# A change to a kernel

A Trainium2 kernel in raw Bass. Each change is traced through the code before it is run; then its result is given, and at the end why.

## The inputs

From the reference program:

~~~python
D_MODEL = 1024
BATCH = 1
SEQ = 512
DEPTH = 1
GRID_W = 64
CTX_LEN = 256
MIX_WIDTH = D_MODEL
POOL_WIDTH = MIX_WIDTH // 2
N_POOL_GROUPS = 4
POOL_GROUP_DIM = POOL_WIDTH // N_POOL_GROUPS
POOL_WINDOWS = (2, 4, 8, 16)
ATTN_WIDTH = MIX_WIDTH - POOL_WIDTH
N_HEADS = 8
HEAD_DIM = ATTN_WIDTH // N_HEADS
NA_KH = 8
NA_KW = 16
NA_QB = 16
NA_KB = 32
NA_NCB = GRID_W // NA_QB
D_FF = 4 * D_MODEL
N_MOD = 6
EPS = 1e-6
N_MEM = 256
MLA_HEADS = 4
QK_NOPE = 128
QK_ROPE = 64
QK_HEAD = QK_NOPE + QK_ROPE
V_HEAD = 128
Q_LORA = 384
KV_LORA = 256
ROPE_THETA = 10000.0
Q_BLOCK = 128
HG_HEADS = 4
HG_DK = 128
HG_DV = 128
HG_CHUNK = 64
MEM_HEADS = 4
MEM_HEAD_DIM = 128
MLA_WIDTH = MLA_HEADS * V_HEAD
HG_KWIDTH = HG_HEADS * HG_DK
HG_WIDTH = HG_HEADS * HG_DV
MEM_WIDTH = MEM_HEADS * MEM_HEAD_DIM
MIX_WIDTH_2 = MLA_WIDTH + HG_WIDTH + MEM_WIDTH
D_FF_2 = -(-8 * D_MODEL // (3 * 256)) * 256
IN_WIDTH = Q_LORA + KV_LORA + QK_ROPE + 2 * HG_KWIDTH + 2 * HG_WIDTH + MEM_WIDTH
def setup_inputs(seed=0):
    out = dict(first_inputs(seed))
    for name, value in second_inputs(seed + 1).items():
        if name != "x":
            out[name + "_2"] = value
    return out
def setup_inputs(seed=0):
    import zlib
    import numpy as np
    out = dict(_drawn_inputs(seed))
    spreads = {}
    factors = {'rpb': 8.0,
     'q_a_norm_2': 3.98,
     'mla_q_norm_2': 4.108,
     'mla_k_norm_2': 4.073,
     'hg_lb_logits_2': 8.0,
     'hg_out_norm_2': 4.307,
     'mem_q_norm_2': 3.57,
     'mla_out_norm_2': 3.622,
     'mem_out_norm_2': 3.83,
     'norm_ffn_2': 2.766}
    for name, (base, spread) in spreads.items():
        noise = np.random.default_rng([zlib.crc32(name.encode()), seed]).standard_normal(out[name].shape)
        drawn = base * np.exp(spread * noise) if base else spread * noise
        out[name] = __import__('jax').numpy.asarray(drawn.astype(out[name].dtype))
    for name, factor in factors.items():
        out[name] = (out[name] * factor).astype(out[name].dtype)
    return out
~~~

## The kernel

This version passes the check below. Parts that the changes do not touch are left out, as marked.

~~~python
import itertools
from collections import namedtuple
import numpy as np
import concourse.bass as bass
from concourse import mybir
F32 = mybir.dt.float32
F32R = mybir.dt.float32r
U8 = mybir.dt.uint8
I32 = mybir.dt.int32
ALU = mybir.AluOpType
ACT = mybir.ActivationFunctionType
AX = mybir.AxisListType.X
EPS = 1e-6
NEG = -1e30
NRAW = 4
NHL = 3
CB = 8
# ... lines 18 to 20 left out
    at = 0
# ... lines 22 to 30 left out
O_ID, O_PERM, O_NA, O_CAUSAL, O_INVF, NCST = 0, 128, 256, 1024, 1152, 1153
WIDE = {"w_in": (12, 16), "w_mem_kv_2": (4, 8), "w_in_2": (14, 18), "w_ukv_2": (4, 8)}
HALF = {"w_mlp_out": 16, "w_down_2": 11, "w_out_2": 4}
def plan_weights():
    plan = []
    def tile(name, m, ks, raw=False):
        plan.extend((name, k, m, raw) for k in ks)
    def wide(name, m0, ks):
        plan.extend((name, k, m0 + j, False) for k in ks for j in range(4))
    def group(tiles, ks):
        plan.extend((name, k, m, False) for k in ks for name, m in tiles)
    late = iter([(sec, k) for sec in range(2, 6) for k in range(8)])
    def mod_rows():
        sec, k = next(late)
        plan.extend(("w_mod", k, 8 * sec + j, True) for j in range(8))
# ... lines 46 to 61 stand in the diff
        tile("w_out", m, range(8))
    group([("w_mem_kv_2", m) for m in range(4)], range(8))
    wide("w_mem_kv_2", 4, range(8))
    for half in range(2):
        if half == 0:
            group([("w_mlp_in", m) for m in range(4)], range(8))
        for m in range(4 if half == 0 else 0, 16):
            tile("w_mlp_in", 16 * half + m, range(8))
        for m in range(8):
            if half == 0:
                mod_rows()
# ... lines 73 to 89 left out
    for half in range(2):
# ... lines 91 to 103 left out
def _wide(name, m):
    lo, hi = WIDE.get(name, (0, 0))
# ... lines 106 to 108 left out
    for at, b in enumerate(PLAN):
# ... lines 110 to 115 left out
    for at, b in enumerate(PLAN):
# ... lines 117 to 124 left out
PLACE, SPLIT, COUNT, RAISED, ROWS = _tables()
SPLIT_AT = list(SPLIT)
def done(name, k, m):
    return COUNT[PLACE[name, k, m]]
# ... lines 129 to 132 left out
def reach(name, k, m, chunks=NHL):
    n, c = number(name, k, m), PLACE[name, k, m] // CB
    return sum(SPLIT_AT[i] < c + NRAW for i in range(min(n + chunks, len(SPLIT))))
class Queue:
    def __init__(self, engine):
        self.engine, self.met = engine, {}
    def wait_ge(self, sem, value):
        if value > self.met.get(sem.name, 0):
            self.engine.wait_ge(sem, value)
            self.met[sem.name] = value
SIGNALS = (
    "raw0 raw1 raw2 raw3 vec_in xq0_in xq1_in ident_in ctx_in cst_in pool_in xn_in bias0_in bias1_in vo_in mem_in "
# ... lines 145 to 151 stand in the diff
    "scores biased top expd recip scaled turned turned_sb weighed attended "
    "mix y y_sq m_sq k_mem v_mem post xt_sum "
    "mk_sq mk_n relu relu_sq y_half y_full lb_v lb_a "
    "post2 add2_v add2_g f_raw sig gate kk q_raw q_silu qk masks angle trig vt_a vt_v "
    "r0_mm r0_cp r0_px r0_v r0_ex r0_a r0_g r1_mm r1_cp r1_px r1_v r1_ex r1_a r1_g "
    "mq mq_sq mq_n gg om_n gg_silu gg_n "
    "lat qp qp_sq qp_g kg k_sq kg_g rope_mm rope qn qn_sq q_n kn kn_sq k_n col col_sb vl_mm vl_a vl_v "
    "mix2_hi mix2 part x2_s x2 ga silu_g gm gu x_out"
).split()
Signals = namedtuple("Signals", SIGNALS)
def before(**stages):
# ... lines 163 to 170 stand in the diff
REST = before(h1=4, hc=4, hm=4, h2=4)
LO = before(b=32, h3=8, lat=5, ml=4, h4=8, fb=22)
ROOTS = ("x ctx mem mix pre_mlp mk0 mk1 mk2 mk3 post_mlp h3 mq0 mq1 mq2 mq3 hg0 hg1 hg2 hg3 lq lk q0 q1 q2 q3 "
         "k0 k1 k2 k3 om ol ffn").split()
# ... lines 175 to 179 left out
def summed(name):
    return SUMMED.index(name) + 1
# ... lines 182 to 199 left out
    of, n = {}, 0
# ... lines 201 to 211 left out
    for half in range(2):
# ... lines 213 to 223 left out
    for half in range(2):
# ... lines 225 to 228 left out
BANK = _banks()
def build(nc, xt, xn, ctxt, memt, pos, wall, vec, cst, invc, hmask, rpbw, poolw, out):
    s = Signals(*[nc.alloc_semaphore(f"s_{n}") for n in SIGNALS])
    raw_in = (s.raw0, s.raw1, s.raw2, s.raw3)
    bias_in = (s.bias0_in, s.bias1_in)
    mask_in = (s.mask0_in, s.mask1_in)
    K = 1024
    base = 16512
    def at(name, offset, shape, dt=F32):
        return nc.alloc_sbuf_tensor_at(name, shape, dt, offset=base + offset)
    xT = at("xT", 0, [128, 8, 512])
    hH = at("hH", 16 * K, [128, 8, 512], F32R)
    hL = at("hL", 32 * K, [128, 8, 512], F32R)
    raw = [at("raw", (48 + 4 * i) * K, [128, CB * 128]) for i in range(NRAW)]
    wH = [at("wH", (64 + 4 * i) * K, [128, CB * 128], F32R) for i in range(NHL)]
    wL = [at("wL", (76 + 4 * i) * K, [128, CB * 128], F32R) for i in range(NHL)]
    tm = [at("tmp", (88 + 2 * i) * K, [128, 512]) for i in range(4)]
    rs = [at("rs", (96 + 2 * i) * K, [128, 512]) for i in range(2)]
    acc = [at("acc", (100 + 2 * i) * K, [128, 512]) for i in range(2)]
# ... lines 248 to 250 left out
    ones = at("ones", t0 + 5312, [128, 128])
    mod = at("mod", t0 + 5824, [128, 48, 2])
    coef = at("coef", t0 + 6208, [128, 5, 8])
# ... lines 254 to 256 left out
    R = t0 + 6656
# ... lines 258 to 261 left out
    hcH = at("hcH", R, [128, 8, 256], F32R)
    hcL = at("hcL", R + 8 * K, [128, 8, 256], F32R)
# ... lines 264 to 266 left out
    kT = at("kT", R + 32 * K, [128, 4, 512])
    kcT = at("kcT", R + 40 * K, [128, 4, 256])
    vO = at("vO", R + 44 * K, [128, 3, 512])
    vC = at("vC", R + 50 * K, [128, 2, 512])
# ... lines 271 to 277 stand in the diff
    bra = [at("bra", Q + 2880 * i, [128, 720]) for i in range(2)]
    bms = [at("bms", Q + 5760 + 3 * K * i, [128, 3, 256]) for i in range(2)]
    P1 = [at("P", Q + 11904 + 2 * K * i, [128, 512]) for i in range(3)]
    PT1 = [at("PTs", Q + 18048 + 2 * K * i, [128, 512]) for i in range(2)]
# ... lines 282 to 325 left out
    bank = [nc.alloc_psum_tensor(f"bank{i}", [128, 512], F32)[:, :] for i in range(8)]
    STAT = bank[7]
# ... lines 328 to 335 left out
    ident = cs[:, O_ID:O_ID + 128]
    perm = cs[:, O_PERM:O_PERM + 128]
    cc = vcs("cc")
# ... lines 339 to 353 left out
    def tensor_program():
        pe = Queue(nc.tensor)
        matmul, transpose = nc.tensor.matmul, nc.tensor.transpose
        freed = [None] * 8
        def claim(b):
            if freed[b]:
                pe.wait_ge(*freed[b])
            return bank[b]
        def weights(name, k, m, width=1):
# ... lines 363 to 365 left out
            lo, hi = p % CB * 128, (p % CB + width) * 128
# ... lines 367 to 371 left out
        def tile(name, m, ks, outs, part=None):
            for n, k in enumerate(ks):
                if part is not None and n not in part:
                    continue
                w_h, w_l, raise_ = weights(name, k, m)
                for o, x in outs:
                    x_h, x_l, sem, value = x(k)
                    pe.wait_ge(sem, value)
                    mm = products(o, w_h, w_l, x_h, x_l, n == 0, n == len(ks) - 1)
                if raise_:
                    mm.then_inc(s.product, 1)
        def group(tiles, ks, x, outs, beside=None):
            for n, k in enumerate(ks):
                x_h, x_l, sem, value = x(k)
                pe.wait_ge(sem, value)
                for (name, m), o in zip(tiles, outs):
                    w_h, w_l, raise_ = weights(name, k, m)
                    mm = products(o, w_h, w_l, x_h, x_l, n == 0, n == len(ks) - 1)
                    if raise_:
                        mm.then_inc(s.product, 1)
                if beside is not None:
                    beside(k)
        def rows(name, m0, ks, tokens, outs, beside=None):
            for n, k in enumerate(ks):
                w_h, w_l, raise_ = weights(name, k, m0, 4)
                for x, o in zip(tokens, outs):
# ... lines 398 to 401 left out
                    mm = matmul(o, x_l, w_h, start=False, stop=n == len(ks) - 1)
                if raise_:
                    mm.then_inc(s.product, 1)
                if beside is not None:
                    beside(k)
        def statistic(name, parts, n=512):
            o = claim(7)
            for i, (sq, lo, hi) in enumerate(parts):
                mm = matmul(o[:, 0:n], ones[lo:hi, :], sq, start=i == 0, stop=i == len(parts) - 1)
            mm.then_inc(s.summed, 1)
            freed[7] = s.root, logged(name)
        def scores(a, i, parts):
            o = claim(a.sc(i))
            for lhsT, rhs, c0, c1, first, last in parts:
                mm = matmul(o[:, c0:c1], lhsT, rhs, start=first, stop=last)
            mm.then_inc(s.scores, 1)
            freed[a.sc(i)] = s.expd, a.base + i + 1
        def turn(a, i):
            o = claim(a.pt(i))
            pe.wait_ge(s.scaled, a.base + i + 1)
            for c in range(0, a.w(i), 128):
                mm = transpose(o[:, c:c + 128], a.P[i % 3][:, c:c + 128], ident)
            mm.then_inc(s.turned, 1)
            freed[a.pt(i)] = s.turned_sb, a.base + i + 1
        def weigh(a, i, o, values):
            pe.wait_ge(s.turned_sb, a.base + i + 1)
            for n, v in enumerate(values):
                mm = matmul(o, v, a.PT[i % 2][:, 128 * n:128 * n + 128], start=n == 0, stop=n == len(values) - 1)
# ... lines 430 to 448 stand in the diff
            o = claim(7)
            pe.wait_ge(s.mod_acc, 8 * (sec - 1))
            for j in range(8):
# ... lines 452 to 486 stand in the diff
            freed[b] = s.k, 2 * (m - 8) + 1
            freed[b2] = s.k, 2 * (m - 8) + 2
            g = m - 8
            o = claim(b3)
            pe.wait_ge(s.pooled, POOL_STEPS[g])
            pe.wait_ge(s.pool_in, 32)
# ... lines 493 to 499 stand in the diff
                    for i in range(n)]
        outs = [claim(i) for i in range(6)]
        rows("w_in", 12, range(8), tokens(hH, hL, X1, 4) + tokens(hcH, hcL, XC, 2), outs, first_values)
# ... lines 503 to 526 left out
        for i in range(near.n + 3):
            if i < near.n:
                near_scores(i)
            if 0 <= i - 2 < near.n:
# ... lines 531 to 537 stand in the diff
        group([("w_out", m) for m in range(4)], range(8), MX, [claim(BANK["w_out", m]) for m in range(4)])
        for m in range(4):
            freed[BANK["w_out", m]] = s.y_sq, m + 1
        for m in range(4, 8):
            tile("w_out", m, range(8), [(claim(BANK["w_out", m]), MX)])
            freed[BANK["w_out", m]] = s.y_sq, m + 1
            if m == 5:
                pe.wait_ge(s.add_v, ADD_V.m + 7)
                statistic("mem", [(acc[1][:, 0:256], 0, 128)], 256)
        def XM(k):
            return hmH[:, k, :], hmL[:, k, :], s.rest_g if k % 2 else s.rest_v, REST.hm + k // 2 + 1
        def mixer_statistic(k):
            if k == 1:
                pe.wait_ge(s.add_g, ADD_G.y + 7)
# ... lines 552 to 556 left out
        outs = [claim(BANK["mem_v", i]) for i in range(2)]
        sums = claim(7)
        def residual_sums(k):
            pe.wait_ge(s.sq, SQ.xt + k + 1)
            matmul(sums, ones[:, :], tm[2 + k % 2][:, :], start=k == 0, stop=k == 7).then_inc(s.xt_sum, 1)
        rows("w_mem_kv_2", 4, range(8), tokens(hmH, hmL, XM, 2), outs, residual_sums)
        freed[7] = s.root, logged("pre_mlp")
# ... lines 564 to 567 left out
        for half in range(2):
# ... lines 569 to 593 left out
        group(fs, range(8), X3, [claim(BANK[t]) for t in fs])
# ... lines 595 to 609 left out
        def recurrence(which):
            ee, aa, px = EE[which], AA[which], PX[which]
            for n, h in enumerate((which, which + 2)):
                mm0, cp0, g0, v0, a0 = 11 * n, 8 * n, 10 * n, 5 * n, 3 * n
                def level(j, lhs, rhs):
                    b = next(ring)
                    o = claim(b)
                    for c in range(4):
                        d = slice(128 * c, 128 * c + 128)
                        mm = matmul(o[:, d], lhs[:, d], rhs[:, d], start=True, stop=True)
# ... lines 620 to 637 left out
                for c in range(3):
                    mm = transpose(o[:, 128 * c:128 * c + 128], ek[:, 128 * c:128 * c + 128], ident)
# ... lines 640 to 647 left out
                for c in range(3):
                    d = slice(128 * c, 128 * c + 128)
                    mm = matmul(o[:, d], ek[:, d], vt[:, c, 128 * h:128 * h + 128], start=True, stop=True)
# ... lines 651 to 657 left out
                for c in range(4):
                    d = slice(128 * c, 128 * c + 128)
                    mm = matmul(o[:, d], vt[:, c, 128 * h:128 * h + 128], aa[:, d], start=True, stop=c == 0)
                    if c:
                        mm = matmul(o[:, d], px[:, 0, 128 * (c - 1):128 * c], eq[:, d], start=False, stop=True)
# ... lines 663 to 690 left out
        def value_rows(n):
            outs = [claim(BANK["vl", 2 * n + i]) for i in range(2)]
            for k in range(2):
# ... lines 694 to 696 left out
                for i, o in enumerate(outs):
                    t = slice(256 * n + 128 * i, 256 * n + 128 * i + 128)
                    mm = products(o, x_h[:, t], x_l[:, t], w_h, w_l, k == 0, k == 1)
# ... lines 700 to 710 left out
        def dense(d):
# ... lines 712 to 729 left out
            elif d < 30:
                j = d - 28
                if j == 0:
                    o = claim(7)
                    pe.wait_ge(s.root, rooted("lk"))
                    for i in range(4):
                        mm = matmul(o[:, i:i + 1], rs[0][0:1, 128 * i:128 * i + 128], ones[0:1, 0:1], start=True,
# ... lines 737 to 824 left out
        for half in range(2):
# ... lines 826 to 845 left out
    def scalar_program():
# ... lines 847 to 849 left out
        held = [None] * 4
        def ahead(name, k, m, chunks=NHL):
            nonlocal split_n
            while split_n < reach(name, k, m, chunks):
                i = split_n
                c = SPLIT_AT[i]
                n = sum(b is not None for b in PLAN[c * CB:c * CB + CB]) * 128
                act.wait_ge(raw_in[c % NRAW], 16 * (c // NRAW + 1))
                if i >= NHL:
                    act.wait_ge(s.product, chunk_done(i - NHL))
                activation(wH[i % NHL][:, 0:n], raw[c % NRAW][:, 0:n], ACT.Copy).then_inc(s.w_hi, 1)
                split_n += 1
        def room(t):
            if held[t]:
                act.wait_ge(*held[t])
        def copy(dst, src, sem, scale=None):
            if scale is None:
                activation(dst, src, ACT.Copy).then_inc(sem, 1)
            else:
                activation(dst, src, ACT.Copy, scale=scale).then_inc(sem, 1)
        def root(name, features, dst, n=512, from_=None):
            if from_ is None:
                act.wait_ge(s.summed, summed(name))
            else:
                act.wait_ge(*from_)
            activation(dst[:, 0:n], STAT[:, 0:n], ACT.Ln, bias=eps[:, 0:1], scale=1.0 / features).then_inc(s.root, 1)
            act.wait_ge(s.root, logged(name))
            activation(dst[:, 0:n], dst[:, 0:n], ACT.Exp, scale=-0.5).then_inc(s.root, 1)
        def square(dst, src, sem):
            activation(dst, src, ACT.Square).then_inc(sem, 1)
        def exponent(a, i):
# ... lines 881 to 883 left out
            activation(a.P[i % 3][:, 0:w], bank[a.sc(i)][:, 0:w], ACT.Exp, bias=small[i % 6][:, 0:1], scale=a.scale,
# ... lines 885 to 888 left out
            act.wait_ge(s.weighed, max(a.base, g - 1))
            copy(a.PT[i % 2][:, 0:w], bank[a.pt(i)][:, 0:w], s.turned_sb)
        nc.scalar.dma_start(vecs[:, :], vec).then_inc(s.vec_in, 16)
# ... lines 892 to 926 stand in the diff
                room(t)
# ... lines 928 to 947 stand in the diff
                g = m - 8
                act.wait_ge(s.pool_mm, g + 1)
                copy(up[:, g, 0:512], bank[BANK["pool", g]], s.pool_y, vc("pool_scale", g))
        for k in range(8):
            ahead("w_in", k, 12)
        act.wait_ge(s.product, done("w_in", 7, 15))
# ... lines 954 to 956 left out
        def near_out(i):
# ... lines 958 to 962 left out
            activation(tm[0][:, :].rearrange("p (r c) -> p c r", c=64),
                       bank[near.o(i)].rearrange("p (c r) -> p c r", r=8), ACT.Copy).then_inc(s.attended, 1)
            act.wait_ge(s.attended, n + 1)
            copy(hH[:, 4 + n, :], tm[0][:, :], s.hi)
        act.wait_ge(s.rest_g, REST.hc + 4)
# ... lines 968 to 1033 left out
        for j in range(8):
            act.wait_ge(s.mult, MULT.h2 + j + 1)
            activation(hH[:, j, :], tm[j % 2][:, :], ACT.Identity, bias=mod[:, 24 + j, 0:1],
                       scale=coef[:, 3, j:j + 1]).then_inc(s.hi, 1)
# ... lines 1038 to 1053 left out
        for half in range(2):
# ... lines 1055 to 1354 left out
        for half in range(2):
# ... lines 1356 to 1369 left out
    def vector_program():
        dve = Queue(nc.vector)
        tt, ts, stt = nc.vector.tensor_tensor, nc.vector.tensor_scalar, nc.vector.scalar_tensor_tensor
        late_n = 0
        def rest(low, src, high, sem):
            tt(low, src, high.bitcast(F32), ALU.subtract).then_inc(sem, 1)
        def late_rows(n):
            nonlocal late_n
            for _ in range(n):
                k, c = late_n % 8, ROWS[16 + late_n]
                dve.wait_ge(raw_in[c % NRAW], 16 * (c // NRAW + 1))
                dve.wait_ge(s.silu_c, 1)
                ck = cc[:, 2 * k:2 * k + 1]
                if k == 0:
                    dve.wait_ge(s.mod_sum, late_n // 8)
                    ts(macc[:, :], raw[c % NRAW][:, :], ck, None, ALU.mult).then_inc(s.mod_acc, 1)
                else:
                    dve.wait_ge(s.mod_acc, late_n)
                    stt(out=macc[:, :], in0=raw[c % NRAW][:, :], scalar=ck, in1=macc[:, :], op0=ALU.mult,
                        op1=ALU.add).then_inc(s.mod_acc, 1)
                late_n += 1
        def late_vector(sec):
            dve.wait_ge(s.mod_sum, sec - 1)
            tt(mod[:, 8 * sec:8 * sec + 8, 0], STAT[:, 0:8], vcs("b_mod")[:, 8 * sec:8 * sec + 8],
               ALU.add).then_inc(s.mod_late, 1)
        def top(a, i):
            g, w = a.base + i, a.w(i)
            b, sm = bank[a.sc(i)], small[i % 6]
            nc.vector.tensor_reduce(sm[:, 0:1], b[:, 0:w], AX, ALU.max, negate=True).then_inc(
                s.biased if a.scale != 1.0 else s.top, 1)
        def normalize(a, i):
            g, w, sm = a.base + i, a.w(i), small[i % 6]
            dve.wait_ge(s.expd, g + 1)
            nc.vector.reciprocal(sm[:, 2:3], sm[:, 1:2]).then_inc(s.recip, 1)
            dve.wait_ge(s.recip, g + 1)
# ... lines 1405 to 1422 stand in the diff
                stt(out=coef[:, c, f0:f0 + 4], in0=mod[:, 8 + f0:12 + f0, c], scalar=1.0,
                    in1=vcs("g_pre_mix")[:, f0:f0 + 4], op0=ALU.add, op1=ALU.mult).then_inc(s.coef_a, 1)
        def first_norm(half):
            dve.wait_ge(s.coef_a, 2 * half + 2)
            for j in range(4 * half, 4 * half + 4):
                dve.wait_ge(s.x_scaled, j + 1)
                if j >= 2:
                    dve.wait_ge(s.rest_g if j % 2 else s.rest_v, REST.h1 + j // 2)
                t = tm[j % 2][:, :]
                ts(t, xq[:, j, :], coef[:, 0, j:j + 1], mod[:, j, 0:1], ALU.mult, ALU.add).then_inc(s.full, 1)
                if j % 2 == 0:
                    dve.wait_ge(s.hi, HI.h1 + j + 1)
                    dve.wait_ge(s.full, FULL.h1 + j + 1)
                    rest(hL[:, j, :], t, hH[:, j, :], s.rest_v)
        first_vectors(0)
        first_coefficients(0)
# ... lines 1439 to 1445 stand in the diff
        for j in range(1, 8):
            dve.wait_ge(s.sq, SQ.c + j + 1)
            if j > 1:
                dve.wait_ge(s.add_v, ADD_V.c + j - 1)
            tt(acc[1][:, 0:256], acc[1][:, 0:256], tm[2 + j % 2][:, 0:256], ALU.add).then_inc(s.add_v, 1)
        def window(g):
            w = (2, 4, 8, 16)[g]
            n = POOL_STEPS[g - 1] if g else 0
            src, length, step, i = up[:, g, :], 528, 1, 0
            dve.wait_ge(s.u, g + 1)
            dve.wait_ge(s.pad, 2)
            while step < w:
                o = pa[i % 2][:, 0:length - step]
                dve.wait_ge(s.pooled, n)
                tt(o, src[:, 0:length - step], src[:, step:length], ALU.add).then_inc(s.pooled, 1)
                src, length, step, i, n = pa[i % 2], length - step, 2 * step, i + 1, n + 1
            lo = w // 2
            dve.wait_ge(s.pooled, n)
            dve.wait_ge(s.pool_in, 32)
            tt(icn[:, g, :], src[:, 8 - lo:520 - lo], icn[:, g, :], ALU.mult).then_inc(s.pooled, 1)
            dve.wait_ge(s.pooled, n + 1)
            tt(icn[:, g, :], icn[:, g, :], up[:, g, 8:520], ALU.subtract).then_inc(s.pooled, 1)
        def context_norm(j0):
            def scale(j):
                dve.wait_ge(s.root, rooted("ctx"))
                if j >= 2:
                    dve.wait_ge(s.rest_g if j % 2 else s.rest_v, REST.hc + j // 2)
                tt(tm[j % 2][:, 0:256], xc[:, j, :], rs[1][:, 0:256], ALU.mult).then_inc(s.mult, 1)
            def shift(j):
                t = tm[j % 2][:, 0:256]
                dve.wait_ge(s.hi, HI.hc + j + 1)
                dve.wait_ge(s.mult, MULT.hc + j + 1)
                ts(t, t, coef[:, 1, j:j + 1], mod[:, j, 1:2], ALU.mult, ALU.add).then_inc(s.full, 1)
                if j % 2 == 0:
                    dve.wait_ge(s.full, FULL.hc + j + 1)
                    rest(hcL[:, j, :], t, hcH[:, j, :], s.rest_v)
            scale(j0)
            scale(j0 + 1)
# ... lines 1484 to 1500 stand in the diff
        nc.vector.tensor_copy(vC[:, 0, :], bank[4]).then_inc(s.v_v, 1)
        for i in range(near.n + 3):
            if i < near.n:
# ... lines 1504 to 1506 left out
                dve.wait_ge(s.bias, 3 * h + 3)
                tt(o, o, bms[h % 2][:, (0, 1, 1, 2)[nb], :], ALU.add).then_inc(s.biased, 1)
                dve.wait_ge(s.biased, i + 1)
# ... lines 1510 to 1518 stand in the diff
        stt(out=coef[:, 3, :], in0=mod[:, 32:40, 0], scalar=1.0, in1=vcs("g_pre_mlp"), op0=ALU.add,
            op1=ALU.mult).then_inc(s.coef_b, 1)
        for j in range(1, 8):
            dve.wait_ge(s.m_sq, j + 1)
            if j > 1:
                dve.wait_ge(s.add_v, ADD_V.m + j - 1)
            tt(acc[1][:, 0:256], acc[1][:, 0:256], tm[2 + j % 2][:, 0:256], ALU.add).then_inc(s.add_v, 1)
        dve.wait_ge(s.root, rooted("mem"))
        dve.wait_ge(s.mix, 8)
        for j in range(9):
            if j < 8:
                if j >= 2:
                    dve.wait_ge(s.rest_g if j % 2 else s.rest_v, REST.hm + j // 2)
                stt(out=tm[j % 2][:, 0:256], in0=xm[:, j, :], scalar=vc("norm_mem_2", j), in1=rs[0][:, 0:256],
                    op0=ALU.mult, op1=ALU.mult).then_inc(s.full, 1)
            if j and j % 2:
                dve.wait_ge(s.hi, HI.hm + j)
                dve.wait_ge(s.full, FULL.hm + j)
                rest(hmL[:, j - 1, :], tm[0][:, 0:256], hmH[:, j - 1, :], s.rest_v)
        dve.wait_ge(s.root, rooted("mix"))
        dve.wait_ge(s.coef_b, 2)
        dve.wait_ge(s.xn_in, 16)
        for j in range(8):
# ... lines 1542 to 1545 left out
            tt(xT[:, j, :], xT[:, j, :], y[:, j, :], ALU.add).then_inc(s.post, 1)
        dve.wait_ge(s.root, rooted("pre_mlp"))
        dve.wait_ge(s.rest_g, REST.hm + 4)
        for j in range(9):
            if j < 8:
                if j >= 2:
                    dve.wait_ge(s.rest_g if j % 2 else s.rest_v, REST.h2 + j // 2)
# ... lines 1553 to 1590 left out
        for half in range(2):
# ... lines 1592 to 1882 left out
        for half in range(2):
            for m in range(11 * half, 11 * half + 11):
                t = tm[m % 4][:, :]
                dve.wait_ge(s.product, done("w_gate_2", 7, m))
                if m >= 4:
                    dve.wait_ge(s.hi, HI.fb + m - 3)
                elif m >= 2:
                    dve.wait_ge(s.add_g, ADD_G.x2 + 10)
                tt(t, bank[BANK["w_gate_2", m]], rsx[:, :], ALU.mult).then_inc(s.ga, 1)
                dve.wait_ge(s.gm, m + 1)
                dve.wait_ge(s.product, done("w_up_2", 7, m))
                tt(t, t, bank[BANK["w_up_2", m]], ALU.mult).then_inc(s.gu, 1)
                dve.wait_ge(s.hi, HI.fb + m + 1)
                dve.wait_ge(s.gu, m + 1)
                rest(bl[m % 11], t, bh[m % 11], s.lo)
            for m in range(8):
                dve.wait_ge(s.product, done("w_down_2", 11 * half + 10, m))
                tt(xT[:, m, :], xT[:, m, :], bank[BANK["w_down_2", 8 * half + m]], ALU.add).then_inc(s.x_out, 1)
    def gpsimd_program():
        pool = Queue(nc.gpsimd)
        tt = nc.gpsimd.tensor_tensor
        split_n = 0
        def ahead(name, k, m, chunks=NHL):
            nonlocal split_n
            while split_n < reach(name, k, m, chunks):
                i = split_n
                c = SPLIT_AT[i]
                n = sum(b is not None for b in PLAN[c * CB:c * CB + CB]) * 128
                pool.wait_ge(s.w_hi, i + 1)
                tt(wL[i % NHL][:, 0:n], raw[c % NRAW][:, 0:n], wH[i % NHL][:, 0:n].bitcast(F32),
                   ALU.subtract).then_inc(s.w_lo, 1)
                split_n += 1
        def rest(low, src, high, sem):
            tt(low, src, high.bitcast(F32), ALU.subtract).then_inc(sem, 1)
# ... lines 1917 to 1947 stand in the diff
            pool.wait_ge(s.cst_in, 16)
            if h >= 2:
                pool.wait_ge(s.biased, 4 * (h - 1))
            for n, j0 in enumerate((16, 8, 0)):
                src = bra[h % 2][:, :].rearrange("p (j f) -> p j f", f=15)[:, 16 - j0:48 - j0, 0:8][:, ::-1, ::-1]
                tt(bms[h % 2][:, n, :].rearrange("p (j f) -> p j f", f=8), src,
                   cs[:, O_NA + 256 * n:O_NA + 256 * n + 256].rearrange("p (j f) -> p j f", f=8),
                   ALU.add).then_inc(s.bias, 1)
        pool.wait_ge(s.pool_mm, 4)
        bias(0)
        for k in range(8):
            ahead("w_in", k, 12)
        for i in range(near.n + 3):
            if i % 8 == 2 and i > 2:
                n = i // 8 - 1
                pool.wait_ge(s.hi, HI.mix + MIXED[4 + n])
# ... lines 1964 to 1968 left out
            if i % 4 == 1 and i < 16:
                g = i // 4
                pool.wait_ge(s.hi, HI.mix + MIXED[g])
# ... lines 1972 to 1975 left out
        for m in range(1, 8):
            ahead("w_out", 7, m)
            if m == 5:
                for j in (1, 3, 5, 7):
                    pool.wait_ge(s.hi, HI.hm + j + 1)
# ... lines 1981 to 1992 left out
        for half in range(2):
# ... lines 1994 to 2113 left out
        for m in range(8):
            ahead("w_out_2", 3, m)
            if m:
                if m > 1:
                    pool.wait_ge(s.add_g, ADD_G.x2 + 3 + m - 1)
# ... lines 2119 to 2122 left out
        for half in range(2):
# ... lines 2124 to 2134 left out
    def sync_program():
        sp = Queue(nc.sync)
        mod_n = 0
        def bias_load(h):
            if h >= 2:
# ... lines 2140 to 2153 stand in the diff
                    for h in range(2):
                        nc.sync.dma_start(vO[64 * h:64 * h + 64, i, :],
# ... lines 2156 to 2167 stand in the diff
                    nc.sync.dma_start(tm[i][:, :], hmask[:, 4 * i:4 * i + 4, :].rearrange("p l t -> p (l t)")
                                      ).then_inc(mask_in[i], 16)
            if c >= NRAW:
                f = c - NRAW
                if f in SPLIT:
                    sp.wait_ge(s.w_lo, SPLIT[f] + 1)
                elif ROWS.index(f) < 16:
                    sp.wait_ge(s.mod_mm, ROWS.index(f) + 1)
                else:
                    sp.wait_ge(s.mod_acc, ROWS.index(f) - 15)
            nc.sync.dma_start(raw[c % NRAW][:, :], wall[c]).then_inc(raw_in[c % NRAW], 16)
# ... lines 2179 to 2220 left out
def _arrays(i):
# ... lines 2222 to 2234 left out
    for n, blk in enumerate(PLAN):
        if blk is not None:
            name, k, m, _ = blk
# ... lines 2238 to 2274 left out
~~~

## The check

Each version is built for the chip and then run in the instruction-level simulator with its race detector on. The run must end, and the outputs must be finite and agree with the reference within bounds. A version can fail by a data race, a semaphore race, a deadlock, NaN or inf, wrong values, a read of memory that it has not written, or a refusal by the build. The simulator fills memory that was never written with NaN and refuses most reads of bytes that still belong to an earlier tile. The race detector takes semaphore waits and drains, with what follows from them, as order. Queue order serves between TensorE's matmuls and transposes, except in the row-tile case below; on another engine it does not order a compute instruction's write after an earlier compute instruction's read, whatever the distance. It also counts as data races, when nothing orders them, two engines on one PSUM bank and 32-partition quadrant, reads included; two matmuls from different row tiles of one tiling mode into one bank and quadrant; and two Pool instructions in which different Q7 cores both read or both write the same 16 partitions, the cores being counted from each operand's start partition. A wait on an engine's compute instruction covers its earlier compute instructions. Most reads of SBUF or PSUM bytes last written under another tensor's name are refused, padding included.

## Change 1, to the kernel above

~~~diff
--- before.py
+++ after.py
@@ -46,16 +46,14 @@
     for half in range(2):
         for k in range(8):
             plan.extend(("w_mod", k, 8 * sec + 4 * half + j, True) for sec in range(2) for j in range(4))
-    group([("w_in", m) for m in range(4)], range(8))
-    for m in range(4, 12):
-        for _ in range(1 if m < 8 else 2):
+        group([("w_in", m) for m in range(6)], range(4 * half, 4 * half + 4))
+    for m in range(6, 12):
+        tile("w_in", m, range(8))
+        for _ in range((0, 0, 2, 4, 4, 6)[m - 6]):
             mod_rows()
-        tile("w_in", m, range(8))
     for k in range(0, 8, 2):
         wide("w_in", 12, range(k, k + 2))
         mod_rows()
-        mod_rows()
-    for _ in range(4):
         mod_rows()
     group([("w_out", m) for m in range(4)], range(8))
     for m in range(4, 8):
@@ -145,7 +143,7 @@
     "pos_in mask0_in mask1_in out_done "
     "w_hi w_lo product "
     "summed root "
-    "ones silu_c mod_mm mod_row mod_col mod_ab coef_a mod_acc mod_sum mod_late coef_b coef_c "
+    "ones sel silu_c mod_mm mod_row mod_col mod_ab coef_a mod_acc mod_sum mod_late coef_b coef_c "
     "sq add_v add_g hi mult full rest_v rest_g lo "
     "x_scaled "
     "u pad q k v_a v_v pooled pool_mm pool_y bias "
@@ -163,8 +161,8 @@
     n = [0, *itertools.accumulate(stages.values())]
     return namedtuple("Before", stages)(*n[:-1])
 SQ = before(x=8, c=8, xt=8, f=8, h3=8, lat=5, om=4, x2=12)
-ADD_V = before(c=7, m=7, h3=7)
-ADD_G = before(x=7, y=7, f=7, lat=3, om=3, x2=10)
+ADD_V = before(x=3, c=7, m=7, h3=7)
+ADD_G = before(x=3, y=7, f=7, lat=3, om=3, x2=10)
 HI = before(h1=8, hc=8, mix=8, hm=8, h2=8, b=32, h3=8, lat=5, ml=4, h4=8, fb=22)
 MULT = before(hc=8, h2=8)
 FULL = before(h1=8, hc=8, hm=8, h2=8)
@@ -271,7 +269,9 @@
     up = at("up", R + 54 * K, [128, 4, 528])
     Q = R + 54 * K + 8448
     xq = at("xq", Q, [128, 8, 512])
-    mrow = [at("mrow", Q + (16 + 4 * i) * K, [2, 1024]) for i in range(2)]
+    mrow = [at("mrow", Q + (16 + 2 * i) * K, [128, 512]) for i in range(2)]
+    cond = at("cond", Q + 20 * K, [128, 8, 32])
+    sel = at("sel", Q + 21 * K, [128, 4])
     pa = [at("pa", Q + 2112 * i, [128, 528]) for i in range(2)]
     icn = at("icn", Q + 4224, [128, 4, 512])
     pw = at("pw", Q + 4224 + 8 * K, [128, 4, 128])
@@ -430,19 +430,21 @@
             mm.then_inc(s.weighed, 1)
         def first_rows(n):
             half, k = divmod(n, 8)
-            pe.wait_ge(raw_in[n % NRAW], 16 * (n // NRAW + 1))
-            pe.wait_ge(s.silu_c, 1)
+            c = ROWS[n]
+            pe.wait_ge(raw_in[c % NRAW], 16 * (c // NRAW + 1))
+            pe.wait_ge(s.silu_c, 2)
+            pe.wait_ge(s.mod_row, half)
             for i in range(2):
-                mm = matmul(bank[2 * half + i][0:2, :], cc[:, 2 * k:2 * k + 2], raw[n % NRAW][:, 512 * i:512 * i + 512],
-                            start=k == 0, stop=k == 7)
+                g = 32 * (2 * i + k % 2)
+                mm = matmul(bank[6][g:g + 32, :], cond[:, k, :], raw[c % NRAW][:, 512 * i:512 * i + 512], start=k < 2,
+                            stop=k >= 6)
             mm.then_inc(s.mod_mm, 1)
         def first_columns(half):
             o = claim(7)
-            pe.wait_ge(s.ident_in, 16)
-            pe.wait_ge(s.mod_row, 2 * half + 2)
-            for j in range(8):
-                mm = matmul(o[:, 2 * j:2 * j + 2], mrow[half][:, 128 * j:128 * j + 128], ident[0:2, 0:2],
-                            start=True, stop=True)
+            pe.wait_ge(s.sel, 3)
+            pe.wait_ge(s.mod_row, half + 1)
+            for j in range(4):
+                mm = matmul(o[:, 4 * j:4 * j + 4], mrow[half][:, 128 * j:128 * j + 128], sel[:, :], start=True, stop=True)
             mm.then_inc(s.mod_col, 1)
             freed[7] = s.mod_ab, 2 * half + 2
         def late_columns(sec):
@@ -452,35 +454,39 @@
                 mm = matmul(o[:, j:j + 1], macc[:, 128 * j:128 * j + 128], ones[:, 0:1], start=True, stop=True)
             mm.then_inc(s.mod_sum, 1)
             freed[7] = s.mod_late, sec - 1
-        pe.wait_ge(s.ones, 2)
-        for n in range(10):
+        pe.wait_ge(s.ones, 3)
+        for n in range(6):
             first_rows(n)
-        freed[0:2] = [(s.mod_row, 1), (s.mod_row, 2)]
+        pe.wait_ge(s.add_g, ADD_G.x + 3)
+        pe.wait_ge(s.add_v, ADD_V.x + 3)
+        statistic("x", [(acc[0][:, :], 0, 128), (acc[1][:, :], 0, 128)])
+        first_rows(6)
+        first_rows(7)
         first_columns(0)
-        pe.wait_ge(s.add_g, ADD_G.x + 7)
-        statistic("x", [(acc[0][:, :], 0, 128)])
-        for n in range(10, 16):
-            first_rows(n)
-        freed[2:4] = [(s.mod_row, 3), (s.mod_row, 4)]
+        freed[6] = s.mod_row, 2
         def X1(k):
             return hH[:, k, :], hL[:, k, :], s.rest_g if k % 2 else s.rest_v, REST.h1 + k // 2 + 1
         def XC(k):
             return hcH[:, k, :], hcL[:, k, :], s.rest_g if k % 2 else s.rest_v, REST.hc + k // 2 + 1
-        def second_columns(k):
-            if k == 1:
+        def second_half(k):
+            if k < 2:
+                for n in range(8 + 4 * k, 12 + 4 * k):
+                    first_rows(n)
+            if k == 2:
                 first_columns(1)
-        us = [("w_in", m) for m in range(4)]
-        outs = [claim(BANK[t]) for t in us]
-        group(us, range(8), X1, outs, second_columns)
+            if k == 7:
+                pe.wait_ge(s.add_v, ADD_V.c + 7)
+                statistic("ctx", [(acc[1][:, 0:256], 0, 128)], 256)
+        first = [("w_in", m) for m in range(6)]
+        group(first, range(8), X1, [claim(BANK[t]) for t in first], second_half)
         for m in range(4):
             freed[BANK["w_in", m]] = s.u, m + 1
-        pe.wait_ge(s.add_v, ADD_V.c + 7)
-        statistic("ctx", [(acc[1][:, 0:256], 0, 128)], 256)
         for m in range(4, 8):
-            tile("w_in", m, range(8), [(claim(BANK["w_in", m]), X1)])
+            if m >= 6:
+                tile("w_in", m, range(8), [(claim(BANK["w_in", m]), X1)])
             freed[BANK["w_in", m]] = s.q, m - 3
         for m in range(8, 12):
-            if m == 9:
+            if m == 11:
                 late_columns(2)
             b, b2, b3 = BANK["w_in", m], BANK["ctx", m], BANK["pool", m - 8]
             tile("w_in", m, range(8), [(claim(b), X1), (claim(b2)[:, 0:256], XC)])
@@ -493,7 +499,7 @@
             matmul(o, pw[:, g, :], icn[:, g, :], start=True, stop=True).then_inc(s.pool_mm, 1)
             freed[b3] = s.pool_y, g + 1
         def first_values(k):
-            if k == 3:
+            if k == 1:
                 late_columns(3)
         def tokens(h_h, h_l, x, n):
             return [lambda k, i=i: (h_h[:, k, 128 * i:128 * i + 128], h_l[:, k, 128 * i:128 * i + 128], *x(k)[2:])
@@ -531,7 +537,7 @@
                 turn(near, i - 2)
             if 0 <= i - 3 < near.n:
                 near_values(i - 3)
-            if i == 28:
+            if i == 4:
                 late_columns(4)
         def MX(k):
             return hH[:, k, :], hL[:, k, :], s.mix, MIXED[k]
@@ -892,35 +898,46 @@
         nc.scalar.dma_start(xq[:, 0:4, :], xt[:, 0:4, :]).then_inc(s.xq0_in, 16)
         nc.scalar.dma_start(xq[:, 4:8, :], xt[:, 4:8, :]).then_inc(s.xq1_in, 16)
         nc.scalar.dma_start(cs[:, 0:O_NA], cst[:, 0:O_NA]).then_inc(s.ident_in, 16)
-        act.wait_ge(s.ones, 2)
+        act.wait_ge(s.ones, 3)
         act.wait_ge(s.vec_in, 16)
+        activation(cond[:, :, 0:2], cc.rearrange("p (k c) -> p k c", c=2), ACT.Silu).then_inc(s.silu_c, 1)
         activation(cc, cc, ACT.Silu).then_inc(s.silu_c, 1)
         nc.scalar.preload_act_table_set("natural_log_exp_and_others")
         for j in range(8):
             act.wait_ge(s.xq1_in if j >= 4 else s.xq0_in, 16)
-            if j == 0:
-                square(acc[0][:, :], xq[:, 0, :], s.sq)
+            if j < 2:
+                square(acc[j][:, :], xq[:, j, :], s.sq)
             else:
                 t = 2 + j % 2
                 room(t)
                 square(tm[t][:, :], xq[:, j, :], s.sq)
-                held[t] = s.add_g, ADD_G.x + j
+                held[t] = (s.add_v, ADD_V.x + j // 2) if j % 2 else (s.add_g, ADD_G.x + j // 2)
         root("x", 1024, rs[0])
-        def first_norm(half):
-            act.wait_ge(s.coef_a, 2 * half + 2)
-            for j in range(4 * half, 4 * half + 4):
-                act.wait_ge(s.x_scaled, j + 1)
-                activation(hH[:, j, :], xq[:, j, :], ACT.Identity, bias=mod[:, j, 0:1],
-                           scale=coef[:, 0, j:j + 1]).then_inc(s.hi, 1)
+        def first_norm(j):
+            act.wait_ge(s.coef_a, 2 * (j // 4) + 2)
+            act.wait_ge(s.x_scaled, j + 1)
+            activation(hH[:, j, :], xq[:, j, :], ACT.Identity, bias=mod[:, j, 0:1],
+                       scale=coef[:, 0, j:j + 1]).then_inc(s.hi, 1)
+        ahead("w_in", 0, 0, 1)
         first_norm(0)
-        ahead("w_in", 0, 0)
+        first_norm(1)
+        ahead("w_in", 0, 0, 2)
+        first_norm(2)
+        first_norm(3)
         nc.scalar.dma_start(xc, ctxt).then_inc(s.ctx_in, 16)
         nc.scalar.dma_start(cs[:, O_NA:], cst[:, O_NA:]).then_inc(s.cst_in, 16)
-        first_norm(1)
-        ahead("w_in", 7, 3)
+        ahead("w_in", 0, 0, 3)
+        ahead("w_in", 4, 0, 1)
+        first_norm(4)
+        first_norm(5)
+        ahead("w_in", 4, 0, 2)
+        first_norm(6)
+        first_norm(7)
+        ahead("w_in", 4, 0, 3)
         for j in range(8):
             act.wait_ge(s.ctx_in, 16)
             if j == 0:
+                act.wait_ge(s.summed, summed("x"))
                 square(acc[1][:, 0:256], xc[:, 0, :], s.sq)
             else:
                 t = 2 + j % 2
@@ -928,20 +945,21 @@
                 square(tm[t][:, 0:256], xc[:, j, :], s.sq)
                 held[t] = s.add_v, ADD_V.c + j
         root("ctx", 1024, rs[1], 256)
+        for j in range(8):
+            act.wait_ge(s.mult, MULT.hc + j + 1)
+            activation(hcH[:, j, :], tm[j % 2][:, 0:256], ACT.Identity, bias=mod[:, j, 1:2],
+                       scale=coef[:, 1, j:j + 1]).then_inc(s.hi, 1)
+        ahead("w_in", 7, 6, 2)
         act.wait_ge(s.pad, 2)
-        for m in range(4):
+        for m in range(12):
+            if m >= 6:
+                ahead("w_in", 7, m)
             act.wait_ge(s.product, done("w_in", 7, m))
-            activation(up[:, m, 8:520].rearrange("p (r c) -> p c r", c=64),
-                       bank[BANK["w_in", m]].rearrange("p (c r) -> p c r", r=8), ACT.Copy).then_inc(s.u, 1)
-        for m in range(4, 12):
-            ahead("w_in", 7, m)
-            act.wait_ge(s.product, done("w_in", 7, m))
-            if m < 8:
+            if m < 4:
+                activation(up[:, m, 8:520].rearrange("p (r c) -> p c r", c=64),
+                           bank[BANK["w_in", m]].rearrange("p (c r) -> p c r", r=8), ACT.Copy).then_inc(s.u, 1)
+            elif m < 8:
                 copy(qT[:, m - 4, :], bank[BANK["w_in", m]], s.q, 0.125)
-                for j in (2 * m - 8, 2 * m - 7):
-                    act.wait_ge(s.mult, MULT.hc + j + 1)
-                    activation(hcH[:, j, :], tm[j % 2][:, 0:256], ACT.Identity, bias=mod[:, j, 1:2],
-                               scale=coef[:, 1, j:j + 1]).then_inc(s.hi, 1)
             else:
                 copy(kT[:, m - 8, :], bank[BANK["w_in", m]], s.k)
                 copy(kcT[:, m - 8, :], bank[BANK["ctx", m]][:, 0:256], s.k)
@@ -1405,18 +1423,28 @@
             ts(a.P[i % 3][:, 0:w], a.P[i % 3][:, 0:w], sm[:, 2:3], None, ALU.mult).then_inc(s.scaled, 1)
         nc.vector.memset(ones[:, :], 1.0).then_inc(s.ones, 1)
         nc.vector.memset(eps[:, :], EPS).then_inc(s.ones, 1)
+        nc.vector.memset(cond[:, :, :], 0.0).then_inc(s.ones, 1)
+        for j in (3, 5, 7):
+            dve.wait_ge(s.sq, SQ.x + j + 1)
+            dve.wait_ge(s.add_v, ADD_V.x + j // 2 - 1)
+            tt(acc[1][:, :], acc[1][:, :], tm[3][:, :], ALU.add).then_inc(s.add_v, 1)
+        dve.wait_ge(s.ident_in, 16)
+        nc.vector.memset(sel[:, :], 0.0).then_inc(s.sel, 1)
+        dve.wait_ge(s.sel, 1)
+        for i in range(2):
+            g = slice(64 * i, 64 * i + 64)
+            tt(sel[g, 2 * i:2 * i + 2], ident[g, 64 * i:64 * i + 2], ident[g, 64 * i + 32:64 * i + 34],
+               ALU.add).then_inc(s.sel, 1)
         dve.wait_ge(s.vec_in, 16)
         def first_vectors(half):
             dve.wait_ge(s.mod_mm, 8 * half + 8)
-            for i in range(2):
-                nc.vector.tensor_copy(mrow[half][:, 512 * i:512 * i + 512],
-                                      bank[2 * half + i][0:2, :]).then_inc(s.mod_row, 1)
+            nc.vector.tensor_copy(mrow[half][:, :], bank[6]).then_inc(s.mod_row, 1)
         def first_coefficients(half):
             f0 = 4 * half
             dve.wait_ge(s.mod_col, half + 1)
             for sec in range(2):
                 tt(mod[:, 8 * sec + f0:8 * sec + f0 + 4, :],
-                   STAT[:, 8 * sec:8 * sec + 8].rearrange("p (j c) -> p j c", c=2),
+                   STAT[:, 0:16].rearrange("p (j s c) -> p j s c", s=2, c=2)[:, :, sec, :],
                    view(vcs("b_mod"), 8 * sec + f0, [[1, 4], [0, 2]]), ALU.add).then_inc(s.mod_ab, 1)
             dve.wait_ge(s.mod_ab, 2 * half + 2)
             for c in range(2):
@@ -1439,7 +1467,8 @@
         dve.wait_ge(s.root, rooted("x"))
         for j in range(8):
             tt(xq[:, j, :], xq[:, j, :], rs[0][:, :], ALU.mult).then_inc(s.x_scaled, 1)
-        first_norm(0)
+            if j == 3:
+                first_norm(0)
         first_vectors(1)
         first_coefficients(1)
         first_norm(1)
@@ -1484,17 +1513,19 @@
             shift(j0)
             shift(j0 + 1)
         dve.wait_ge(s.rest_g, REST.h1 + 4)
-        for m in range(4, 12):
-            late_rows(1 if m < 8 else 2)
-            if m < 8:
-                window(m - 4)
-                context_norm(2 * m - 8)
-            if m == 9:
-                late_vector(2)
-        for k in range(1, 8, 2):
-            late_rows(2)
-            if k == 3:
-                late_vector(3)
+        for j in range(0, 8, 2):
+            context_norm(j)
+        window(0)
+        window(1)
+        late_rows(2)
+        window(2)
+        late_rows(4)
+        window(3)
+        late_rows(2)
+        late_vector(2)
+        late_rows(8)
+        late_vector(3)
+        late_rows(8)
         dve.wait_ge(s.product, done("w_in", 7, 15))
         nc.vector.tensor_copy(vE[:, 0, :], bank[0]).then_inc(s.v_v, 1)
         nc.vector.tensor_copy(vE[:, 2, :], bank[2]).then_inc(s.v_v, 1)
@@ -1510,9 +1541,7 @@
                 top(near, i)
             if 0 <= i - 1 < near.n:
                 normalize(near, i - 1)
-            if i % 8 == 3 and i < 32:
-                late_rows(1)
-            if i == 28:
+            if i == 5:
                 late_vector(4)
         dve.wait_ge(s.mod_late, 3)
         tt(coef[:, 2, :], mod[:, 16:24, 0], vcs("g_post_mix"), ALU.mult).then_inc(s.coef_b, 1)
@@ -1917,31 +1946,36 @@
         def add_squares(sums, j, there, first):
             pool.wait_ge(there, first + j + 1)
             tt(sums, sums, tm[2 + j % 2][:, :], ALU.add).then_inc(s.add_g, 1)
-        for j in range(1, 8):
-            if j > 1:
-                pool.wait_ge(s.add_g, ADD_G.x + j - 1)
+        for j in (2, 4, 6):
+            if j > 2:
+                pool.wait_ge(s.add_g, ADD_G.x + j // 2 - 1)
             add_squares(acc[0][:, :], j, s.sq, SQ.x)
-        def first_norm(half):
-            for j in range(4 * half + 1, 4 * half + 4, 2):
-                pool.wait_ge(s.full, FULL.h1 + j + 1)
-                pool.wait_ge(s.hi, HI.h1 + j + 1)
-                rest(hL[:, j, :], tm[1][:, :], hH[:, j, :], s.rest_g)
-        first_norm(0)
-        ahead("w_in", 0, 0)
+        def first_norm(j):
+            pool.wait_ge(s.full, FULL.h1 + j + 1)
+            pool.wait_ge(s.hi, HI.h1 + j + 1)
+            rest(hL[:, j, :], tm[1][:, :], hH[:, j, :], s.rest_g)
+        ahead("w_in", 0, 0, 1)
         first_norm(1)
+        ahead("w_in", 0, 0, 2)
+        first_norm(3)
+        ahead("w_in", 0, 0, 3)
+        ahead("w_in", 4, 0, 1)
+        first_norm(5)
+        ahead("w_in", 4, 0, 2)
+        first_norm(7)
+        ahead("w_in", 4, 0, 3)
         pool.wait_ge(s.hi, HI.h1 + 8)
         pool.wait_ge(s.full, FULL.h1 + 8)
         nc.gpsimd.dma_start(pw[:, :, :], poolw).then_inc(s.pool_in, 16)
         nc.gpsimd.dma_start(icn[:, :, :], invc.partition_broadcast(128)).then_inc(s.pool_in, 16)
         nc.gpsimd.memset(up[:, :, 0:8], 0.0).then_inc(s.pad, 1)
         nc.gpsimd.memset(up[:, :, 520:528], 0.0).then_inc(s.pad, 1)
-        ahead("w_in", 7, 3)
-        for m in range(4, 12):
+        for j in (1, 3, 5, 7):
+            pool.wait_ge(s.full, FULL.hc + j + 1)
+            rest(hcL[:, j, :], tm[1][:, 0:256], hcH[:, j, :], s.rest_g)
+        ahead("w_in", 7, 6, 2)
+        for m in range(6, 12):
             ahead("w_in", 7, m)
-            if m < 8:
-                j = 2 * m - 7
-                pool.wait_ge(s.full, FULL.hc + j + 1)
-                rest(hcL[:, j, :], tm[1][:, 0:256], hcH[:, j, :], s.rest_g)
         nc.gpsimd.dma_start(xT[:, :, :], xn).then_inc(s.xn_in, 16)
         def bias(h):
             pool.wait_ge(bias_in[h % 2], 16 * (h // 2 + 1))
@@ -2140,14 +2174,14 @@
                 sp.wait_ge(s.bias, 3 * (h - 1))
             nc.sync.dma_start(bra[h % 2][:, :], rpbw[h]).then_inc(bias_in[h % 2], 16)
         first_v = PLACE["w_in", 0, 12] // CB
-        late_mod = ROWS[16 + 20:16 + 24]
+        first_out = PLACE["w_out", 0, 0] // CB
         h_f = PLACE["w_in_2", 0, 10] // CB
         for c in range(NCHUNK):
             if c == first_v + NRAW:
                 sp.wait_ge(s.pool_mm, 4)
                 bias_load(0)
                 bias_load(1)
-            if c == late_mod[0] + NRAW:
+            if c == first_out + 1:
                 sp.wait_ge(s.v_a, 2)
                 sp.wait_ge(s.v_v, 2)
                 for i in range(3):
@@ -2156,12 +2190,9 @@
                                           vE[64 - 64 * h:128 - 64 * h, i + h, :]).then_inc(s.vo_in, 16)
                 bias_load(2)
                 bias_load(3)
-            if c == late_mod[1] + NRAW:
-                bias_load(4)
-                bias_load(5)
-            if c == late_mod[2] + NRAW:
-                bias_load(6)
-                bias_load(7)
+            if c == first_out + NRAW:
+                for h in range(4, 8):
+                    bias_load(h)
             if c == h_f + NRAW:
                 sp.wait_ge(s.lo, LO.b + 32)
                 for i in range(2):
~~~

### Trace

1. Hunks in order.
 - Plan: w_in m 0..5 becomes two six-tile groups (k 0..3, k 4..7), each after its 8 w_mod chunks. Late rows move.
 - Signals: `sel` is added. ADD_V.x=3 and ADD_G.x=3 replace ADD_G.x=7.
 - SBUF: mrow becomes [128,512] x2; cond and sel are new at Q+20K and Q+21K.
 - PE: first_rows goes into bank 6 in four 32-partition strips; first_columns uses sel; the statistic takes two parts; the group has six banks with rows beside it. late_columns move.
 - ACT: a second Silu into cond, squares into acc[0] and acc[1], first_norm per tile, context tiles earlier.
 - DVE: memset of cond, sums in acc[1], sel built, first_norm(0) inside the scaling loop, late rows regrouped.
 - Pool: three adds, interleaved rest. SP: bias loads moved.

2. Chunk count. Rows fill chunks 0-7, splits 8-10, rows 11-18, splits 19-21; m=6, 7, 8 are 22, 23, 24. Late rows: 0+0+2+4+4+6 = 16, plus 2 for each of four wide steps, gives 24. The old plan gave 4+8+8+4 = 24. DVE does 2+4+2+8+8 = 24. The counts agree.

3. Layout. xq ends at Q+16K; mrow takes Q+16K..20K; cond is 8*32*4 = 1 KiB to Q+21K; sel is 16 bytes. No two of these overlap. P1 and PT1 share the range but belong to the attention stage, which comes after these tiles are consumed. Closed by the printed stage order.

4. Bank 6 accumulation. `g = 32 * (2 * i + k % 2)`: k=0 starts strips 0 and 64, k=1 starts 32 and 96, and k=2..7 accumulate. The Trainium skill's PSUM page makes the bit clearing per bank and quadrant, so a start on one strip leaves the others alone. K=128 throughout, so these are column tiles of one row tile. For half 1, `pe.wait_ge(s.mod_row, half)` holds the rewrite until DVE has copied half 0. All 128 partitions are written, because each strip is 32 wide and cond is zero outside columns 0:2. Closed.

5. Column selection. sel has ones at (0,0), (1,1), (32,0), (33,1), (64,2), (65,3), (96,2), (97,3). Thus o[:, 4j+2s+c] sums both parities for section s, and the chunk order (sec, then j) puts section i in half i of the 1024 columns. The reader `"p (j s c) -> p j s c"` with `[:, :, sec, :]` matches. The memset of sel is followed by `dve.wait_ge(s.sel, 1)`, and PE waits for 3. Closed.

6. Squares of x. ACT writes acc[0] and acc[1] at j=0,1. Pool adds j=2,4,6 and DVE j=3,5,7, each waiting sq >= j+1. `held` for j=3 is add_v 1, for j=7 add_v 3; for j=6, add_g 3. PE waits for both sums. ACT's context square into acc[1] waits for `summed("x")`. Closed.

7. Is there a cycle in the first half? Chunk 8 loads after mod_mm 5, and chunk 11 after mod_mm 8. PE's rows 8..11 need chunks 11..14, and chunk 14 needs w_lo 3. Pool reaches that after first_norm(3), which needs full 4 and hi 4, coming from DVE and ACT with coef_a 2. None of that depends on rows 8..15. Chunk 19 needs mod_mm 13, raised after k=1; its split i=3 also needs chunk 8 consumed, at k=1 m=1. first_columns(1) at k=2 needs mod_row 2, which DVE gives after mod_mm 16, and first_norm(4) follows coef_a 4. PE's k=4 comes after. No cycle.

8. Later order. The ctx statistic follows k=7, with split i=5 done before. ACT then writes hcH and splits chunks 22 and 23. Late rows 28..31 need w_lo 10 for chunk 31. Chunk 27 (i=9) is not reachable at m=7 (27 < 23+4 is false) but is at m=8. ACT reaches m=8 after product m=7, which does not need window(3). late_columns(2) at m=11 needs mod_acc 8; rows 33 and 34 need only mod_acc 3 and 4. No cycle. The bank map for six tiles is in lines left out; `freed[6] = s.mod_row, 2` protects bank 6 for a later claim.

9. The Silu pair on ACT. The lines are `activation(cond[:, :, 0:2], cc.rearrange(...), ACT.Silu).then_inc(s.silu_c, 1)` and then `activation(cc, cc, ACT.Silu).then_inc(s.silu_c, 1)`. The first reads the 16 columns of cc on 128 partitions; the second writes the same bytes. Does anything order that write after that read? Before the first stand waits on ones 3 and vec_in 16; between the two there is no wait and no drain. silu_c reaches 1 with the first, but no `act.wait_ge(s.silu_c, 1)` stands there. The check states that queue order on an engine other than TensorE does not order a write after an earlier read, whatever the distance. Could a wait on another engine's work cover it? No: the instructions are adjacent, so nothing intervenes. The old code had only the in-place instruction, which has no partner.

10. Does the same rule hold elsewhere in the code? DVE's first_norm rewrites tm[0] at j=2 only after `s.rest_v`, its own read's signal; root waits `s.root` between Ln and Exp; window waits pooled before each reuse. The pair in step 9 is a place without such a wait. The data would probably be right in time, but the detector goes by order. A related point: late_rows waits silu_c >= 1, now met by the cond write, and then reads `ck` from cc. The count for the cc write is 2. That wait therefore no longer covers the cc write by its own value; DVE is covered transitively, because first_vectors waited for mod_mm, raised after PE's `silu_c, 2`. That one closes.

11. Weighing. Step 9 is present on every schedule and sits near the start, before any output. Sums, banks, chunk order and waits elsewhere close. The forecast is a data race on cc between the two ACT Silu instructions: a write after a read with no semaphore between.

Verdict before the run: it fails with a data race (chance of passing: 10 in 100).

### Result

The version passed the check. It also gave the right result on a Trainium2 chip.

## Why change 1 passed

A near version failed with a data race:

~~~text
PsumBankConflict: PSUM bank conflict (core 0): PE WRITE(bank7) and the earlier PE WRITE(bank7) both use PSUM bank 7, partitions 0-31, and nothing orders them: the earlier instruction is PE instruction #22 and engine PE is only synchronized with PE instructions through #18. PSUM collision: two Tensor Engine matmuls from different row tiles (stationary operands at SBUF partitions 0 and 64, tiling mode 64x128) write the same PSUM bank quadrant (partitions 0-127 and 0-127) without ordering. The PE array runs different row tiles of one tiling mode concurrently; on trn2 this is NRT error 1004 (PSUM_COLLISION) at 4 or more fp32 columns per matmul and silently wrong sums at 1-2 columns.
[cut]
~~~

From that version to this one (the hunks that bear on the fault; 4 others are left out):

~~~diff
--- before.py
+++ after.py
@@ -272,5 +272,5 @@
     mrow = [at("mrow", Q + (16 + 2 * i) * K, [128, 512]) for i in range(2)]
     cond = at("cond", Q + 20 * K, [128, 8, 32])
-    sel = at("sel", Q + 21 * K, [128, 2])
+    sel = at("sel", Q + 21 * K, [128, 4])
     pa = [at("pa", Q + 2112 * i, [128, 528]) for i in range(2)]
     icn = at("icn", Q + 4224, [128, 4, 512])
@@ -444,9 +444,6 @@
             pe.wait_ge(s.sel, 3)
             pe.wait_ge(s.mod_row, half + 1)
-            for i in range(2):
-                g = slice(64 * i, 64 * i + 64)
-                for j in range(4):
-                    mm = matmul(o[:, 8 * i + 2 * j:8 * i + 2 * j + 2], mrow[half][g, 128 * j:128 * j + 128], sel[g, :],
-                                start=True, stop=True)
+            for j in range(4):
+                mm = matmul(o[:, 4 * j:4 * j + 4], mrow[half][:, 128 * j:128 * j + 128], sel[:, :], start=True, stop=True)
             mm.then_inc(s.mod_col, 1)
             freed[7] = s.mod_ab, 2 * half + 2
@@ -1434,8 +1430,10 @@
             tt(acc[1][:, :], acc[1][:, :], tm[3][:, :], ALU.add).then_inc(s.add_v, 1)
         dve.wait_ge(s.ident_in, 16)
-        tt(sel[:, :], ident[:, 0:2], ident[:, 32:34], ALU.add).then_inc(s.sel, 1)
-        for n, g in enumerate((64, 96)):
-            dve.wait_ge(s.sel, n + 1)
-            tt(sel[:, :], sel[:, :], ident[:, g:g + 2], ALU.add).then_inc(s.sel, 1)
+        nc.vector.memset(sel[:, :], 0.0).then_inc(s.sel, 1)
+        dve.wait_ge(s.sel, 1)
+        for i in range(2):
+            g = slice(64 * i, 64 * i + 64)
+            tt(sel[g, 2 * i:2 * i + 2], ident[g, 64 * i:64 * i + 2], ident[g, 64 * i + 32:64 * i + 34],
+               ALU.add).then_inc(s.sel, 1)
         dve.wait_ge(s.vec_in, 16)
         def first_vectors(half):
@@ -1447,5 +1445,5 @@
             for sec in range(2):
                 tt(mod[:, 8 * sec + f0:8 * sec + f0 + 4, :],
-                   STAT[:, 8 * sec:8 * sec + 8].rearrange("p (j c) -> p j c", c=2),
+                   STAT[:, 0:16].rearrange("p (j s c) -> p j s c", s=2, c=2)[:, :, sec, :],
                    view(vcs("b_mod"), 8 * sec + f0, [[1, 4], [0, 2]]), ALU.add).then_inc(s.mod_ab, 1)
             dve.wait_ge(s.mod_ab, 2 * half + 2)
~~~

The place most easily broken is `first_columns`, where two sections' sums meet in bank 7. The line that keeps it right is `matmul(o[:, 4 * j:4 * j + 4], mrow[half][:, 128 * j:128 * j + 128], sel[:, :], start=True, stop=True)`: the stationary operand spans all 128 partitions, so there is one row tile and queue order serves.

The near version contracted `mrow[half][g, ...]` with `g` starting at 0 and then 64. Its message names two PE writes to bank 7 with stationary operands at partitions 0 and 64, tiling mode 64x128. The pair is likely an `i = 0` matmul and an `i = 1` matmul. Disjoint output columns did not help; the message counts bank and quadrant, and the skill's PSUM page says the same of different row tiles.

Here the section is chosen by columns instead. `sel` is `[128, 4]`, zeroed, with its ones in columns 0:2 on partitions 0, 1, 32 and 33, and in columns 2:4 on partitions 64, 65, 96 and 97. Column 4j+2s+c is read back by `"p (j s c) -> p j s c"`. PE waits `s.sel` 3, the memset plus two adds.

`first_rows` also packs bank 6, but with `cond[:, k, :]` at K=128: its four strips are column tiles of one row tile.

The trace in hindsight. Step 9 went wrong. It took `activation(cc, cc, ACT.Silu)` after the read of `cc` into `cond` as a race, applying the stated queue-order rule literally, and step 11 carried that into the verdict. The detector accepted the pair, and the chip result was right. The printed text does not show why; the second instruction also reads the bytes it overwrites, but whether that matters to the detector is not run. Whether the near version holds the same two lines is not shown, since 4 hunks of its diff are left out; the quoted part of its message concerns PE only.

Step 5 checked the values and the `sel` wait but not the row tiles in bank 7. The full-height `mrow[half][:, ...]` and `sel[:, :]` would have closed that before the run.

Step 8 has a slip: chunks 33 and 34 free chunks 29 and 30, so they wait for `mod_acc` 4 and 5, not 3 and 4. Both remain below the 8 that `late_columns(2)` needs, so its conclusion stands.

To carry over. When small matmuls are packed into one PSUM bank, check the start partition and height of each stationary operand: different row tiles of one tiling mode that write one bank and quadrant collide even at disjoint columns when nothing orders them, while a full-height contraction with a selector matrix stays in one row tile.
